# A change to a kernel

A Trainium2 kernel in Tile. Each change is traced through the code before it is run; then its result is given, and at the end why.

## The inputs

From the reference program:

~~~python
D_MODEL = 1024
BATCH = 1
SEQ = 256
DEPTH = 2
GRID_W = 64
CTX_LEN = 256
ROPE_THETA = 10000.0
NORM_EPS = 1e-6
LB_FLOOR = 1e-30
Q_BLOCK = 128
CHUNK = 64
DA_HEADS = 4
DA_QK_DIM = 64
DA_V_DIM = 2 * DA_QK_DIM
HG_HEADS = 4
HG_K_DIM = 64
HG_V_DIM = 64
GD_HEADS = 4
GD_K_DIM = 64
GD_V_DIM = 64
GD_CONV = 3
FFN_CONV = 3
D_FF = 2816
DA_QK_W = DA_HEADS * 2 * DA_QK_DIM
DA_V_W = DA_HEADS * DA_V_DIM
HG_K_W = HG_HEADS * HG_K_DIM
HG_V_W = HG_HEADS * HG_V_DIM
GD_K_W = GD_HEADS * GD_K_DIM
GD_V_W = GD_HEADS * GD_V_DIM
MIX_W = DA_V_W + HG_V_W + GD_V_W
IN_SPLIT = (DA_QK_W, DA_QK_W, DA_V_W, HG_K_W, HG_V_W, 2 * HG_K_W, HG_V_W,
            2 * GD_K_W + GD_V_W, 2 * GD_HEADS, 2 * GD_HEADS, GD_V_W)
IN_COLS = sum(IN_SPLIT)
F32 = jnp.float32
kernel_name = "hybrid_diffattn_hgrn2_gdn_convffn_dit"
_drawn_inputs = setup_inputs
def setup_inputs(seed: int = 0) -> dict:
    key = jax.random.key(seed)
    ks = jax.random.split(key, 24)
    def nrm(k, shape, s):
        return jax.random.normal(k, shape, F32) * s
    dt = jnp.exp(jax.random.uniform(ks[15], (DEPTH, 2, GD_HEADS), F32, math.log(1e-3), math.log(1e-1)))
    return {
        'x': nrm(ks[0], (BATCH, SEQ, D_MODEL), 1.0),
        'c': nrm(ks[1], (BATCH, D_MODEL), 1.0),
        'ctx': nrm(ks[2], (BATCH, CTX_LEN, D_MODEL), 1.0),
        'c_ctx': nrm(ks[3], (D_MODEL,), 1.0),
        'ada_w': nrm(ks[4], (DEPTH, D_MODEL, 6 * D_MODEL), 0.5 * D_MODEL ** -0.5),
        'ada_b': nrm(ks[5], (DEPTH, 6 * D_MODEL), 0.01),
        'norm_g': 1.0 + nrm(ks[6], (DEPTH, 4, D_MODEL), 0.02),
        'w_in': nrm(ks[7], (DEPTH, D_MODEL, IN_COLS), D_MODEL ** -0.5),
        'w_out': nrm(ks[8], (DEPTH, MIX_W, D_MODEL), MIX_W ** -0.5),
        'da_lambda': nrm(ks[9], (DEPTH, 4, DA_QK_DIM), 0.1),
        'da_subln_g': 1.0 + nrm(ks[10], (DEPTH, DA_V_DIM), 0.02),
        'hg_lb_logits': nrm(ks[11], (DEPTH, 2, HG_K_W), 0.1),
        'hg_norm_g': 1.0 + nrm(ks[12], (DEPTH, HG_V_DIM), 0.02),
        'gd_conv_w': nrm(ks[13], (DEPTH, GD_CONV, 2 * GD_K_W + GD_V_W), GD_CONV ** -0.5),
        'gd_a_log': jnp.log(jax.random.uniform(ks[14], (DEPTH, 2, GD_HEADS), F32, 1.0, 16.0)),
        'gd_dt_bias': dt + jnp.log(-jnp.expm1(-dt)),
        'gd_norm_g': 1.0 + nrm(ks[16], (DEPTH, GD_V_DIM), 0.02),
        'ffn_w_up': nrm(ks[17], (DEPTH, D_MODEL, 2 * D_FF), D_MODEL ** -0.5),
        'ffn_conv_w': nrm(ks[18], (DEPTH, FFN_CONV, 2 * D_FF), FFN_CONV ** -0.5),
        'ffn_conv_b': nrm(ks[19], (DEPTH, 2 * D_FF), 0.01),
        'ffn_w_down': nrm(ks[20], (DEPTH, D_FF, D_MODEL), D_FF ** -0.5),
    }
def setup_inputs(seed=0):
    import zlib
    import numpy as np
    out = dict(_drawn_inputs(seed))
    spreads = {}
    factors = {'norm_g': 2.873,
     'da_lambda': 4.228,
     'da_subln_g': 8.0,
     'hg_lb_logits': 8.0,
     'hg_norm_g': 8.0,
     'gd_norm_g': 8.0,
     'ffn_conv_b': 8.0}
    for name, (base, spread) in spreads.items():
        noise = np.random.default_rng([zlib.crc32(name.encode()), seed]).standard_normal(out[name].shape)
        drawn = base * np.exp(spread * noise) if base else spread * noise
        out[name] = jnp.asarray(drawn.astype(out[name].dtype))
    for name, factor in factors.items():
        out[name] = (out[name] * factor).astype(out[name].dtype)
    return out
~~~

## The kernel

This version passes the check below. Parts that the changes do not touch are left out, as marked.

~~~python
import itertools
import math
from contextlib import ExitStack
import numpy as np
import concourse.bacc as bacc
import concourse.bass as bass
import concourse.tile as tile
from concourse import mybir
from concourse.bass_utils import run_bass_kernel_spmd
F32 = mybir.dt.float32
F32R = mybir.dt.float32r
U32 = mybir.dt.uint32
AF = mybir.ActivationFunctionType
ALU = mybir.AluOpType
AX = mybir.AxisListType
PSUM = bass.MemoryType.PSUM
P = 128
D = 1024
KT = 8
DEPTH = 2
NCTX = 256
NTOK = 512
DFF = 2816
GROUPS = [(0, 8), (8, 8), (16, 6)]
EPS = 1e-6
LEVELS = 6
SPLIT = 4
POOL_LO = 3
R2, RAW, WHI, WLO = 16, 4, 3, 2
UPS, HEAD = 6, 6
RATE = 110, 110, 40, 70, 28, 24
GD_Q, GD_K, GD_V, GD_G = 0, 2, 4, 6
HG_Q, HG_G, HG_F, HG_I = 8, 10, 12, 16
DA_K, DA_V, DA_Q = 18, 22, 26
N_IN = 30
def in_columns():
    base = np.cumsum([0, 512, 512, 512, 256, 256, 512, 256, 768, 8, 8, 256])
    daq, dak, dav, hgq, hgi, hgf, hgg, gdq, ga, gb, gdg = base[:11].tolist()
    starts = [gdq + 128 * i for i in range(6)] + [gdg, gdg + 128]
    starts += [hgq, hgq + 128, hgg, hgg + 128]
    starts += [hgf + 128 * i for i in range(4)] + [hgi, hgi + 128]
    starts += [dak + 128 * i for i in range(4)]
    starts += [dav + 128 * i for i in range(4)]
    starts += [daq + 128 * i for i in range(4)]
    ab = []
    for h2 in range(2):
        for kind in (ga, gb):
            for d in range(2):
                for hp in range(2):
                    ab.append(kind + d * 4 + hp * 2 + h2)
    return starts, ab
V_OFF = {}
_n = 0
for _name, _w in (("g", 32), ("adab", 48), ("subln", 1), ("lbl", 4), ("hgn", 1), ("gdn", 1),
                  ("cw", 18), ("fw", 132), ("fb", 44), ("alog", 4), ("dt", 4)):
    V_OFF[_name] = (_n, _w)
    _n += _w
V_N = _n
C_OFF = {}
# ... lines 60 to 65 left out
C_N = _n
def constants():
    c = np.zeros((P, C_N), np.float32)
    def put(name, a):
        o, w = C_OFF[name]
        c[:, o:o + w] = a
# ... lines 72 to 74 left out
    same = (i[:, None] // 64) == (i[None] // 64)
# ... lines 76 to 92 left out
    for lev in range(LEVELS):
        b = 1 << lev
        sib = (r // (2 * b)) == (j // (2 * b))
        rl, jl = (r // b) % 2 == 0, (j // b) % 2 == 0
        hg.append(sib & (rl != jl))
    put("hgm", np.concatenate(hg, 1))
    n_freq = 16
# ... lines 100 to 107 left out
TABLES = {"le": "natural_log_exp_and_others", "silu": "silu_and_others", "sig": "sigmoid_and_others"}
def order_of(d):
    return list(range(8)) if d == 0 else [3, 2, 1, 0, 7, 6, 5, 4]
class Kernel:
    def __init__(self, ctx, tc, I, out, dbg=None):
        self.tc, self.nc, self.I, self.out, self.dbg = tc, tc.nc, I, out, dbg
        self.table, self.table_ins, self.members, self.prev_members = None, None, [], []
        E = ctx.enter_context
        self.cp = E(tc.tile_pool(name="cp", bufs=1))
        self.pool = E(tc.tile_pool(name="pool", bufs=1))
        self.ps = {n: E(tc.tile_pool(name=f"ps{n}", bufs=b, space=PSUM)) for n, b in (("d", 2), ("a", 2), ("g", 2), ("h", 2))}
        self.BUFS = {"h": 8, "g": 5, "fk": 4, "qk": 5, "kq": 2, "r2": R2, "d2": 3, "g2": 3, "h2": 4, "hv": 2, "raw": RAW, "whi": WHI, "wlo": WLO}
        self.uid = 0
        self.ring = itertools.cycle(["g"] * 5 + ["kq"] * 2 + ["fk"] * 4)
        self.memo, self.mod = {}, {}
    def nm(self, s):
        self.uid += 1
        return f"{s}_{self.uid}"
    def pg(self, tag, name, dtype=F32):
        return self.pool.tile([P, 1024], dtype, tag=tag, bufs=self.BUFS[tag], name=self.nm(name))
    def tmp(self, tag, name):
        return self.pool.tile([P, 512], F32, tag=tag, bufs=self.BUFS[tag], name=self.nm(name))
    def alt(self, n):
        return self.nc.gpsimd if n % POOL_LO == 1 else self.nc.vector
    def halves(self, tag, name):
        t = self.pg(tag, name)
        return [t[:, :512], t[:, 512:]]
    def small(self, tag, w, bufs=2):
        return self.pool.tile([P, w], F32, tag=f"s{tag}", bufs=bufs, name=self.nm("s" + tag))
    def bank(self, p, name):
        return self.ps[p].tile([P, 512], F32, tag="b", name=self.nm(name))
    def dump(self, name, ap):
        if self.dbg is not None and name in self.dbg:
            self.nc.sync.dma_start(self.dbg[name], ap)
    def _dep(self, ins, names):
        x = getattr(ins, "ins", ins)
        for n in names:
            self.tc.add_manual_dep(
                x, n, mybir.DependencyInfo(mybir.DependencyClass.NoSync, mybir.DependencyReason.DATA), reason="table order")
        return x.name
    def tables(self, want):
        if self.table == want:
            return
        ins = self.nc.scalar.preload_act_table_set(TABLES[want])
        names = list(self.members)
        if self.table_ins is not None:
            names.append(self.table_ins)
        self.table_ins = self._dep(ins, names)
        self.members = []
        self.table = want
    def act(self, out, in_, func, scale=1.0, bias=None, accum_out=None):
        want = {AF.Exp: "le", AF.Ln: "le", AF.Silu: "silu", AF.Sigmoid: "sig"}.get(func)
        kw = {}
        if bias is not None:
            kw["bias"] = bias
        if accum_out is not None:
            kw["accum_out"] = accum_out
        if want is not None:
            self.tables(want)
        ins = self.nc.scalar.activation(out, in_, func, scale=scale, **kw)
        if want is not None:
            self.members.append(self._dep(ins, [self.table_ins]))
        return ins
    def load_consts(self):
        nc = self.nc
        self.c = self.cp.tile([P, C_N], F32, name="consts")
        self.v = [self.cp.tile([P, V_N], F32, name=f"vec{l}") for l in range(DEPTH)]
        self.cT = self.cp.tile([P, KT, 2], F32, name="cT")
        self.cs = self.cp.tile([P, KT, 32], F32, name="cs")
        nc.sync.dma_start(self.cT, self.I["cT"])
        nc.sync.dma_start(self.c, self.I["consts"])
        nc.sync.dma_start(self.v[0], self.I["vec"][0])
        self.load_x(0)
        nc.vector.memset(self.cs, 0.0)
        self.act(self.cs[:, :, 0:2], self.cT, AF.Silu)
    def load_x(self, ly):
        self.x = []
        for k in range(KT):
            t = self.tmp("r2", "x")
            if ly == 0:
                self.nc.sync.dma_start(t, self.I["xT"][:, k, :])
            else:
                self.nc.sync.dma_start(t[:, NCTX:], self.xs[:, k, :])
            self.x.append(t)
    def C(self, name, a=0, b=None):
        o, w = C_OFF[name]
        return self.c[:, o + a:o + (w if b is None else b)]
    def V(self, ly, name, a=0, b=None):
        o, w = V_OFF[name]
        return self.v[ly][:, o + a:o + (w if b is None else b)]
    def load_raw(self, src, cols):
        raw = self.pg("raw", "raw")
        self.nc.sync.dma_start(raw[:, :cols], src)
        return raw
    def wload(self, src, kg=8, m=128, eng=None):
        nc = self.nc
        cols = kg * m
        raw = self.load_raw(src, cols)
        hi = self.pg("whi", "whi", F32R)
        lo = self.pg("wlo", "wlo", F32R)
        nc.scalar.copy(hi[:, :cols], raw[:, :cols])
        (eng or nc.vector).tensor_sub(lo[:, :cols], raw[:, :cols], hi[:, :cols].bitcast(F32))
        view = lambda t: t[:, :cols].rearrange("p (k m) -> p k m", m=m)
        return view(hi), view(lo)
    def dense(self, ps, w, acts, lo, hi, start=True, stop=True):
        nc = self.nc
        wh, wl = w
        n = len(acts)
        for k in range(n):
            ah, al = acts[k][:, 0, lo:hi], acts[k][:, 1, lo:hi]
            nc.tensor.matmul(ps, wh[:, k, :], ah, start=start and k == 0, stop=False)
            nc.tensor.matmul(ps, wl[:, k, :], ah, start=False, stop=False)
            nc.tensor.matmul(ps, wh[:, k, :], al, start=False, stop=stop and k == n - 1)
    def dense_gen(self, ps, w, acts, lo, hi):
        nc = self.nc
        wh, wl = w
        n = len(acts)
        for k in range(n):
            ah, al = acts[k][:, 0, lo:hi], acts[k][:, 1, lo:hi]
            nc.tensor.matmul(ps, wh[:, k, :], ah, start=k == 0, stop=False)
            nc.tensor.matmul(ps, wl[:, k, :], ah, start=False, stop=False)
            nc.tensor.matmul(ps, wh[:, k, :], al, start=False, stop=k == n - 1)
            if k % 3 == 2:
                yield
    def split_act(self, page, src, lo, hi, eng="v"):
        self.nc.scalar.copy(page[:, 0, lo:hi], src)
        e = self.nc.vector if eng == "v" else self.nc.gpsimd
        e.tensor_sub(page[:, 1, lo:hi], src, page[:, 0, lo:hi].bitcast(F32))
    def act_page(self, tag, name):
        return self.pg(tag, name, F32R).rearrange("p (s t) -> p s t", s=2)
    def ada(self, ly, blocks):
        nc = self.nc
        if ly not in self.mod:
            self.mod[ly] = self.cp.tile([P, 48, 2], F32, name=f"mod{ly}")
        mod = self.mod[ly]
        for j in blocks:
            ps = self.bank("d", "ada")
            for kc in range(4):
                w = self.load_raw(self.I["ada_w"][ly, j, kc], 1024).rearrange("p (k n) -> p k n", k=2)
                for kk in range(2):
                    k = 2 * kc + kk
                    g = k % 4
                    nc.tensor.matmul(ps[32 * g:32 * g + 32, :], self.cs[:, k, :], w[:, kk, :], start=k < 4, stop=k >= 4,
                                     tile_position=(0, 32 * g))
            st = self.tmp("d2", "adas")
            nc.vector.tensor_copy(st, ps)
            ps2 = self.bank("d", "ada2")
            for i in range(4):
                nc.tensor.transpose(ps2[:, 128 * i:128 * i + 128], st[:, i * 128:(i + 1) * 128], self.C("ident"))
            sm = self.small("adr", 8)
            nc.vector.reduce_sum(sm, ps2.rearrange("p (a g s) -> p a s g", a=4, g=4)[:, :, 0:2, :], axis=AX.X)
            nc.vector.tensor_tensor(
                mod[:, 4 * j:4 * j + 4, :], sm.rearrange("p (a s) -> p a s", s=2),
                self.V(ly, "adab", 4 * j, 4 * j + 4).unsqueeze(2).to_broadcast([P, 4, 2]), ALU.add)
    def ada_col(self, ly, piece, k, s):
        return self.mod[ly][:, piece * 8 + k, s:s + 1]
    def ada_scale(self, ly, which, half):
        key = "sc", ly, which, half
        if key not in self.memo:
            t = self.cp.tile([P, 4, 2], F32, name=f"sc{ly}_{which}_{half}")
            c = 8 * (1 if which == 0 else 4) + 4 * half
            g = self.V(ly, "g", 16 * which + 4 * half, 16 * which + 4 * half + 4).unsqueeze(2).to_broadcast([P, 4, 2])
            self.nc.vector.scalar_tensor_tensor(t, self.mod[ly][:, c:c + 4, :], 1.0, g, ALU.add, ALU.mult)
            self.memo[key] = t
        return self.memo[key]
    def ada_gate(self, ly, which):
        if ("gt", ly, which) not in self.memo:
            t = self.cp.tile([P, 8, 2], F32, name=f"gt{ly}_{which}")
            piece = 2 if which == 0 else 5
            g = self.V(ly, "g", 16 * which + 8, 16 * which + 16).unsqueeze(2).to_broadcast([P, 8, 2])
            self.nc.vector.tensor_tensor(t, self.mod[ly][:, piece * 8:piece * 8 + 8, :], g, ALU.mult)
            self.memo["gt", ly, which] = t
        return self.memo["gt", ly, which]
    def streams(self, lo):
        return [(s, 256 * s, 256 * s + 256) for s in range(2) if 256 * s >= lo]
    def sumsq_begin(self):
        return self.bank("a", "ss")
    def sumsq_add(self, ps, k, src, a, b):
        sq = self.tmp("g2", "sq")
        self.nc.scalar.activation(sq[:, a:b], src, AF.Square)
        g = k % 4
        self.nc.tensor.matmul(ps[32 * g:32 * g + 32, a:b], self.C("ones", 0, 32), sq[:, a:b], start=k < 4, stop=k >= 4,
                              tile_position=(0, 32 * g))
    def sumsq_end(self, ps, a, b):
        nc = self.nc
        s1 = self.tmp("h2", "ss1")
        nc.vector.tensor_copy(s1[:, a:b], ps[:, a:b])
        ps2 = self.bank("a", "ss2")
        nc.tensor.matmul(ps2[:, a:b], self.C("ones"), s1[:, a:b], start=True, stop=True)
        r = self.tmp("h2", "rstd")
        self.act(s1[:, a:b], ps2[:, a:b], AF.Ln, scale=1.0 / (32 * D), bias=self.C("eps"))
        self.act(r[:, a:b], s1[:, a:b], AF.Exp, scale=-0.5)
        return r
    def norm_x(self, a, b):
        ps = self.sumsq_begin()
        for k in range(KT):
            self.sumsq_add(ps, k, self.x[k][:, a:b], a, b)
        r = self.sumsq_end(ps, a, b)
        return r
    def norm_mod(self, ly, which, pages, k, r, a, b):
        nc = self.nc
        A = self.ada_scale(ly, which, k // 4)
        t = self.tmp("d2", "xn")
        for s, c, d in self.streams(a):
            if c < b:
                B = self.ada_col(ly, 0 if which == 0 else 3, k, s)
                nc.vector.scalar_tensor_tensor(t[:, c:d], self.x[k][:, c:d], A[:, k % 4, s:s + 1], r[:, c:d], ALU.mult, ALU.mult)
                hi, lo = pages[k][:, 0, c:d], pages[k][:, 1, c:d]
                nc.scalar.activation(hi, t[:, c:d], AF.Identity, bias=B)
                nc.vector.scalar_tensor_tensor(lo, t[:, c:d], B, hi.bitcast(F32), ALU.add, ALU.subtract)
    def norm_all(self, ly, which, pages, a, b):
        r = self.norm_x(a, b)
        for k in range(KT):
            self.norm_mod(ly, which, pages, k, r, a, b)
            yield
    def new_pages(self):
        return [self.act_page("h", "h") for k in range(KT)]
    def residual(self, ly, which, ys, ss, s, a, b):
        nc = self.nc
        r = self.sumsq_end(ss, a, b)
        G = self.ada_gate(ly, which)
        for k in range(KT):
            t = self.tmp("d2", "rs")
            e = nc.gpsimd if k % 2 else nc.vector
            e.tensor_mul(t[:, a:b], ys[k][:, a:b], r[:, a:b])
            nc.vector.scalar_tensor_tensor(self.x[k][:, a:b], t[:, a:b], G[:, k, s:s + 1], self.x[k][:, a:b], ALU.mult, ALU.add)
            yield
    def conv3(self, dst, ps, w3, bias):
        nc = self.nc
        n = dst.shape[1] // 256
        if bias is None:
            nc.scalar.activation(dst, ps, AF.Copy, scale=w3[1])
        else:
            nc.scalar.activation(dst, ps, AF.Identity, scale=w3[1], bias=bias)
        dv = dst.rearrange("p (s t) -> p s t", s=n)
        pv = ps.rearrange("p (s t) -> p s t", s=n)
        nc.vector.scalar_tensor_tensor(dv[:, :, 1:], pv[:, :, :255], w3[0], dv[:, :, 1:], ALU.mult, ALU.add)
        nc.vector.scalar_tensor_tensor(dv[:, :, :255], pv[:, :, 1:], w3[2], dv[:, :, :255], ALU.mult, ALU.add)
    def proj_copy(self, ly, idx, hT, lo, dst):
        w = self.wload(self.I["w_in"][ly, idx], 8, 128)
        ps = self.bank("d", "in")
        yield from self.dense_gen(ps[:, lo:], w, hT, lo, NTOK)
        self.evac(idx, dst[:, lo:], ps[:, lo:])
        yield
    def evac(self, idx, dst, src):
        if idx % 2:
            self.nc.scalar.copy(dst, src)
        else:
            self.nc.vector.tensor_copy(dst, src)
    def proj_part(self, ly, idx, hT, a, b, dst, bank="d"):
        w = self.wload(self.I["w_in"][ly, idx], 8, 128, self.alt(idx) if b - a == 256 else None)
        ps = self.bank(bank, "in")
        yield from self.dense_gen(ps[:, a:b], w, hT, a, b)
        if idx < GD_G:
            self.conv3(dst[:, a:b], ps[:, a:b], [self.V(ly, "cw", 3 * idx + j, 3 * idx + j + 1) for j in range(3)], None)
        else:
            self.evac(idx, dst[:, a:b], ps[:, a:b])
        yield
    def head_end(self, o, gcol, gate, inv_n, ones, lo, p, tag, mtag):
        nc = self.nc
        sq = self.tmp(tag, "fsq")
        nc.scalar.activation(sq[:, lo:], o[:, lo:], AF.Square)
        ps2 = self.bank(p, "fin")
        nc.tensor.matmul(ps2[:, lo:], ones, sq[:, lo:], start=True, stop=True)
        self.act(sq[:, lo:], ps2[:, lo:], AF.Ln, scale=inv_n, bias=self.C("eps"))
        self.act(sq[:, lo:], sq[:, lo:], AF.Exp, scale=-0.5)
        nc.vector.scalar_tensor_tensor(o[:, lo:], o[:, lo:], gcol, sq[:, lo:], ALU.mult, ALU.mult)
        if gate is not None:
            nc.vector.tensor_mul(o[:, lo:], o[:, lo:], gate[:, lo:])
        page = self.act_page(mtag, "mix")
        self.split_act(page, o[:, lo:], lo, NTOK, "g")
        return page
    def bmm(self, pv, L, R, items):
        for n, c in enumerate(items):
            l, r = L(c), R(c)
            for h in (0, 64):
                self.nc.tensor.matmul(pv[h:h + 64, n], l[h:h + 64], r[h:h + 64], start=True, stop=True)
    def relay(self, p, dst, srcs):
        nc = self.nc
        ps = self.bank(p, "rel")
# ... lines 388 to 394 left out
        for h in range(2):
            for q in range(2):
# ... lines 397 to 399 left out
                else:
                    nc.vector.tensor_copy(o, i)
    def gdn_gates(self, ly, ab):
        nc = self.nc
        ps = self.bank("g", "abt")
        pv = ps[:, 0:64].rearrange("p (c j) -> p c j", j=8)
        for c in range(8):
            for h2 in range(2):
                nc.tensor.matmul(pv[64 * h2:64 * h2 + 64, c, :], ab[0:16, 64 * c:64 * c + 64], self.C("ident", 8 * h2, 8 * h2 + 8)[0:16],
                                 start=True, stop=True)
        a = self.small("a", 32)
        beta = self.small("beta", 32)
        v5 = lambda t: t.rearrange("p (hp hf s c) -> p hp hf s c", hp=2, hf=2, s=2)
        for hp in range(2):
            for d in range(2):
                j = d * 2 + hp
                src = lambda j: pv[:, :, j].rearrange("p (hf c) -> p hf c", hf=2)
                nc.vector.tensor_scalar(v5(a)[:, hp, :, 1 - d, :], src(j), self.V(ly, "dt", j, j + 1), None, ALU.add)
                nc.vector.tensor_copy(v5(beta)[:, hp, :, 1 - d, :], src(4 + j))
        self.act(beta, beta, AF.Exp, scale=-1.0)
        nc.vector.tensor_scalar(beta, beta, 1.0, None, ALU.add)
# ... lines 421 to 434 left out
        ps = self.bank("g", "gc")
        pg = ps[:, 0:64]
        lv = la.rearrange("p (q s c) -> p q s c", s=2, c=4)
        for s in range(2):
            po = pg[:, 16 * s:16 * s + 16].rearrange("p (q c) -> p q c", c=4)
            for h in (0, 64):
                nc.tensor.matmul(po[h:h + 64], self.C("inc2", 64 * s, 64 * s + 64)[h:h + 64], lv[h:h + 64, :, s, :], start=True, stop=True)
        nc.tensor.matmul(pg[:, 32:64], self.C("bones"), la, start=True, stop=True)
        gc = self.small("gc", 32)
        nc.vector.tensor_copy(gc.rearrange("p (q s c) -> p s q c", s=2, c=4), pg[:, 0:32].rearrange("p (s q c) -> p s q c", s=2, c=4))
        kd = self.small("kd", 32)
        nc.vector.tensor_tensor(kd, pg[:, 32:64], gc, ALU.subtract)
        nc.vector.tensor_scalar(kd, kd, 0.0, None, ALU.min)
        self.act(kd, kd, AF.Exp)
        be = self.small("be", 32)
# ... lines 450 to 452 left out
    def gdn(self, ly, hp, G, kq, v, last, res):
# ... lines 454 to 468 left out
        for hf in range(2):
# ... lines 470 to 496 left out
            N = X[:, 0:256]
# ... lines 498 to 522 left out
                def joint(c0, c1, bit0):
                    ap = MT[:, 256 * bit0 + 64 * c0:256 * bit0 + 64 * c0 + 1]
                    return bass.AP(tensor=ap.tensor, offset=ap.offset,
                                   ap=[list(ap.ap[0]), [2 * b, (c1 - c0) * 32 // b], [b + (256 if bit0 == 0 else -256), 2], [1, b]])
# ... lines 527 to 549 left out
            U, wT, kt, Sst = X, pC[:, 512:1024], bk, MT
            def scaled(dst, src, n):
                nc.gpsimd.tensor_tensor(s4(dst), two(src), sel(n).rearrange("p (s c) -> p s c", s=2).unsqueeze(3).to_broadcast([P, 2, 4, 64]), ALU.mult)
            scaled(bk, ktok, "be")
# ... lines 554 to 564 left out
            def pair(t, i):
                ap = t[:, 64 * (3 - i):64 * (3 - i) + 1]
                return bass.AP(tensor=ap.tensor, offset=ap.offset, ap=[list(ap.ap[0]), [64 + 128 * i, 2], [1, 64]])
# ... lines 568 to 609 left out
    def hgrn_lb(self):
        nc = self.nc
        l = [self.V(i, "lbl") for i in range(DEPTH)]
        m, e0, e1, s, r = (self.small(f"lb{i}", 4, 1) for i in range(5))
        nc.vector.tensor_tensor(m, l[0], l[1], ALU.max)
        nc.vector.tensor_sub(e0, l[0], m)
        nc.vector.tensor_sub(e1, l[1], m)
        self.act(e0, e0, AF.Exp)
        self.act(e1, e1, AF.Exp)
        nc.vector.tensor_add(s, e0, e1)
        nc.vector.reciprocal(r, s)
        nc.vector.tensor_mul(e0, e0, r)
        nc.vector.tensor_mul(e1, e1, r)
        self.lbs = []
        for ly in range(DEPTH):
            lb = self.cp.tile([P, 4], F32, name=f"lb{ly}")
            om = self.cp.tile([P, 4], F32, name=f"om{ly}")
            fl = self.cp.tile([P, 4], F32, name=f"fl{ly}")
            if ly == 0:
                nc.vector.tensor_sub(lb, e0, e0)
            else:
                nc.vector.tensor_add(lb, e0, e1)
                nc.vector.tensor_sub(lb, lb, e0)
            nc.vector.tensor_scalar(om, lb, -1.0, 1.0, ALU.mult, ALU.add)
            nc.vector.tensor_scalar(fl, lb, 1e-30, None, ALU.max)
            self.lbs.append((om, fl))
# ... lines 636 to 651 left out
    def hgrn(self, ly, hp, FK, hi, q, gate, last, res):
        nc = self.nc
        w0 = 4 if last else 0
        lo = 64 * w0
# ... lines 656 to 678 left out
        def scores(kk, qq):
            ps = self.bank("h", "hs")
            self.bmm(wk(ps)[:, w0:], kk, qq, range(w0, 8))
            return ps
        ps = scores(lambda w: kd[:, 64 * w:64 * w + 64], lambda w: q[:, 64 * w:64 * w + 64])
        nc.scalar.copy(Stot[:, lo:], ps[:, lo:])
        yield
        for lev in range(LEVELS):
            b = 1 << lev
            nb = 512 // b
            def joint(t, a, e):
                ap = t[:, 0, a:e]
                return bass.AP(tensor=ap.tensor, offset=ap.offset,
                               ap=[list(ap.ap[0]), [2 * b, (e - a) // (2 * b)], [512 + b, 2], [1, b]])
# ... lines 693 to 697 left out
            T = Tl[lev]
            def tot(a, first):
                s0, i0, step = (0, 2 * (a // (2 * b)) + 1, nb - 1) if first else (1, 2 * (a // (2 * b)) + 1, -nb - 1)
                ap = T[:, s0, i0:i0 + 1]
                return bass.AP(tensor=ap.tensor, offset=ap.offset,
                               ap=[list(ap.ap[0]), [2, (NTOK - a) // (2 * b)], [step, 2], [0, b]])
# ... lines 704 to 740 left out
    def da_lambda(self, ly):
        nc = self.nc
        lam_init = 0.8 - 0.6 * math.exp(-0.3 * ly)
        lt = self.tmp("d2", "lam")
        nc.sync.dma_start(lt[:, :256], self.I["lam"][ly])
        l = lt[:, :256].rearrange("p (a b d) -> p a b d", a=2, b=2)
        pr = lt[:, 256:384].rearrange("p (a d) -> p a d", a=2)
# ... lines 748 to 751 left out
        nl = self.cp.tile([P, 1], F32, name=f"nlam{ly}")
        nc.vector.tensor_sub(nl, s[:, 1:2], s[:, 0:1])
        nc.vector.tensor_scalar(nl, nl, -lam_init, None, ALU.add)
        gs = self.cp.tile([P, 1], F32, name=f"subg{ly}")
        nc.vector.tensor_scalar(gs, self.V(ly, "subln"), 1.0 - lam_init, None, ALU.mult)
        return nl, gs
    def da_values(self, dv):
        ps = self.bank("a", "vt")
        for tt in range(4):
            self.nc.tensor.transpose(ps[:, 128 * tt:128 * tt + 128], dv[:, 128 * tt:128 * tt + 128], self.C("ident"))
        vt = self.pool.tile([P, 512], F32, tag="vt", bufs=2, name=self.nm("vt"))
        self.nc.scalar.copy(vt, ps)
        return vt
    def rope(self, t):
        nc = self.nc
        t = t[:, NCTX:]
        ps = self.bank("a", "rope")
        nc.tensor.matmul(ps[:, :256], self.C("perm"), t, start=True, stop=True)
        r = self.tmp("d2", "rope")[:, :256]
        nc.vector.tensor_tensor(r, ps[:, :256], self.C("sin"), ALU.mult)
        nc.vector.tensor_tensor(t, t, self.C("cos"), ALU.mult)
        nc.vector.tensor_tensor(t, t, r, ALU.add)
    def da(self, ly, h, q, k, vt, nl, gs, last, res):
        nc = self.nc
        lo = NCTX if last else 0
        o = self.tmp("r2", "do")
        for s, a, b in self.streams(lo):
            nk = 2 if s == 0 else 4
            wts = []
            for qt in range(2):
                e, rc = [], []
                for m in range(2):
                    ps = self.bank("a", "sc")
                    nc.tensor.matmul(ps[:, :128 * nk], q[64 * m:64 * m + 64, a + 128 * qt:a + 128 * qt + 128],
                                     k[64 * m:64 * m + 64, :128 * nk], start=True, stop=True)
                    mx = self.small("mx", 1, 4)
                    nc.vector.reduce_max(mx, ps[:, :128 * nk], axis=AX.X)
# ... lines 789 to 792 left out
                    nc.vector.reciprocal(sm, sm)
                    e.append(em)
                    rc.append(sm)
                nc.vector.tensor_tensor(rc[1], rc[1], nl, ALU.mult)
                nc.vector.tensor_scalar(e[0], e[0], rc[0], None, ALU.mult)
# ... lines 798 to 803 left out
                nc.scalar.copy(wt[:, :128 * nk], pt[:, :128 * nk])
                wts.append(wt)
                yield
            po = self.bank("a", "do")
# ... lines 808 to 812 left out
            yield
        res[h] = self.head_end(o, gs, None, 1.0 / 128, self.C("ones"), lo, "a", "r2", "qk")
        yield
    def weave(self, *lists, until=None):
        gens = [[g, n, 0.0] for g, n in lists]
        stop = lists[until][0] if until is not None else None
        while gens:
            x = min(gens, key=lambda x: x[2])
            try:
                next(x[0])
                x[2] += 1.0 / x[1]
            except StopIteration:
                gens.remove(x)
                if x[0] is stop:
                    return
    def mixers(self, ly, hT, last, pending):
        nc = self.nc
        qlo = NCTX if last else 0
        ab = self.tmp("r2", "ab")
        kq = [self.pg("kq", "kq").rearrange("p (s t) -> p s t", s=2) for hp in range(2)]
        gv = [self.tmp("r2", "gv") for hp in range(2)]
        gg, hg, hq = [[None] * 2 for i in range(3)]
        hf = [None] * 4
        R = {}
        tiles = []
        for hp in range(2):
            tiles += [(GD_K + hp, kq[hp][:, 0, :]), (GD_Q + hp, kq[hp][:, 1, :]), (GD_V + hp, gv[hp])]
        late = [(base + i, (l, i)) for base, l, n in ((HG_F, hf, 4), (HG_Q, hq, 2), (HG_G, hg, 2), (GD_G, gg, 2)) for i in range(n)]
        banks = iter("aahh" if ly == 0 else "")
        def part(idx, dst, a, b, bank="d"):
            if a >= qlo or idx // 2 not in (GD_Q // 2, GD_G // 2, HG_Q // 2, HG_G // 2):
                if isinstance(dst, tuple):
                    l, i = dst
                    if l[i] is None:
                        l[i] = self.tmp("r2", "raw")
                    dst = l[i]
                yield from self.proj_part(ly, idx, hT, a, b, dst, bank)
        def head(a, b, more):
            w = self.wload(self.I["w_ab"][ly], 8, 16)
            ps = self.bank("g", "ab")
            self.dense(ps[0:16, a:b], w, hT, a, b)
            nc.vector.tensor_copy(ab[0:16, a:b], ps[0:16, a:b])
            yield
            for n, (idx, dst) in enumerate(tiles + more):
                yield from part(idx, dst, a, b, "d" if n < 2 else next(banks, "d"))
        def tail():
            for n, (idx, dst) in enumerate(late):
                yield from part(idx, dst, NCTX if last and n < 4 else qlo if n >= 4 else 0, NTOK)
        if last:
            self.weave((head(0, NCTX, late[:4]), HEAD * 3), (pending, 16))
            self.weave((head(NCTX, NTOK, []), 1))
        else:
            self.weave((head(0, NTOK, []), 1))
        for idx, dst in tiles:
            l = qlo if idx // 2 == GD_Q // 2 else 0
            self.act(dst[:, l:], dst[:, l:], AF.Silu)
        G = self.gdn_gates(ly, ab)
        nl, gs = self.da_lambda(ly)
        mix = {}
        def gd():
            for hp in range(2):
                go = {}
                yield from self.gdn(ly, hp, G, kq[hp], gv[hp], last, go)
                mix[6 + hp] = self.head_end(go[hp], self.V(ly, "gdn"), gg[hp], 1.0 / 64, self.C("bones"), qlo, "g", "r2", "g")
                yield
        gd = gd()
        self.weave((tail(), 30), (gd, RATE[5]), until=0)
        for t in hq + hg + gg:
            self.act(t[:, qlo:], t[:, qlo:], AF.Silu)
        FK = self.hgrn_gates(ly, hf)
        vts = {}
        def in_proj():
            seq = [("hi", HG_I, i, 0) for i in range(2)]
            for i in range(4):
                seq += [("dk", DA_K, i, 0), ("dv", DA_V, i, 0), ("dq", DA_Q, i, qlo)]
            for n, base, i, lo in seq:
                if n == "dk":
                    page = self.pg("qk", "qk")
                t = {"dk": lambda: page[:, :512], "dq": lambda: page[:, 512:]}.get(n, lambda: self.tmp("r2", "raw"))()
                yield from self.proj_copy(ly, base + i, hT, lo, t)
                if n in ("dk", "dq"):
                    self.rope(t)
                elif n == "dv":
                    vts[i] = self.da_values(t)
                R[n, i] = t
            R["done"] = True
        def hgr(hp):
            while "done" not in R:
                yield
            yield from self.hgrn(ly, hp, FK[hp], R["hi", hp], hq[hp], hg[hp], last, mix)
        def att():
            for h in range(4):
                while ("dq", h) not in R:
                    yield
                yield from self.da(ly, h, R["dq", h], R["dk", h], vts[h], nl, gs, last, mix)
        gens = [(in_proj(), RATE[0]), (gd, RATE[1]), (hgr(0), RATE[2]), (hgr(1), RATE[2] - 1), (att(), RATE[3])]
        if ly == 0:
            gens.append((self.ada_gen([(0, j) for j in range(4, 12)] + [(1, j) for j in range(12)]), RATE[4]))
        self.weave(*gens)
        return [mix[i] for i in range(8)]
    def ada_gen(self, blocks):
        for ly, j in blocks:
            self.ada(ly, [j])
            yield
    def out_proj(self, ly, mix, ss, a, b):
        for m in range(KT):
            w = self.wload(self.I["w_out"][ly, m], eng=self.alt(m))
            ps = self.bank("d", "op")
            self.dense(ps[:, a:b], w, mix, a, b)
            self.nc.vector.tensor_copy(self.ys[m][:, a:b], ps[:, a:b])
            self.sumsq_add(ss, m, ps[:, a:b], a, b)
            yield
    def sub_end(self, ly, which, ss, s, a, b, pages):
        yield from self.residual(ly, which, self.ys, ss, s, a, b)
        if pages is not None:
            yield from self.norm_all(ly + which, 1 - which, pages, a, b)
    def sub_layer(self, ly, which, lo, work, pages):
        chain = None
        for s, a, b in self.streams(lo):
            ss = self.sumsq_begin()
            gens = [(work(ss, a, b), KT)]
            if chain is not None:
                gens.append((chain, 16))
            self.weave(*gens)
            chain = self.sub_end(ly, which, ss, s, a, b, pages)
        return chain
    def ffn_up(self, ly, f, half, hT, a, b, u):
        ft = half * 22 + f
        w = self.wload(self.I["w_up"][ly, ft], eng=self.alt(half) if b - a == 256 else None)
        ps = self.bank("d", "up")
        self.dense(ps[:, a:b], w, hT, a, b)
        self.conv3(u[:, a:b], ps[:, a:b], [self.V(ly, "fw", 3 * ft + j, 3 * ft + j + 1) for j in range(3)],
                   self.V(ly, "fb", ft, ft + 1))
    def ffn_gate(self, us, lo):
        self.act(us[0][:, lo:], us[0][:, lo:], AF.Silu)
        self.nc.gpsimd.tensor_mul(us[0][:, lo:], us[0][:, lo:], us[1][:, lo:])
        page = self.act_page(next(self.ring), "gT")
        self.split_act(page, us[0][:, lo:], lo, NTOK, "g")
        return page
    def ffn(self, ly, hT, lo, pending):
        nc = self.nc
        ys = None
        if lo:
            self.weave((pending, 1))
        for gi, (f0, fn) in enumerate(GROUPS):
            gT = []
            f = f0
            if gi == 0 and lo == 0:
                us = [self.halves("qk", "u") for i in range(SPLIT)]
                def part(a, b):
                    for i in range(SPLIT):
                        for half in range(2):
                            self.ffn_up(ly, i, half, hT, a, b, us[i][half])
                            yield
                self.weave((part(0, NCTX), UPS), (pending, 16))
                self.weave((part(NCTX, NTOK), 1))
                gT = [self.ffn_gate(u, lo) for u in us]
                f = SPLIT
            for f in range(f, f0 + fn):
                us = self.halves("qk", "u")
                for half in range(2):
                    self.ffn_up(ly, f, half, hT, lo, NTOK, us[half])
                gT.append(self.ffn_gate(us, lo))
            if ys is None:
                ys = self.ys = [self.tmp("r2", "yf") for m in range(KT)]
            def down(ss, a, b):
                for m in range(KT):
                    w = self.wload(self.I[f"w_down{gi}"][ly, m], fn, eng=self.alt(m) if b - a == 256 else None)
                    ps = self.bank("d", "dn")
                    self.dense(ps[:, a:b], w, gT, a, b)
                    if gi == 0:
                        nc.vector.tensor_copy(ys[m][:, a:b], ps[:, a:b])
                    else:
                        nc.vector.tensor_tensor(ys[m][:, a:b], ys[m][:, a:b], ps[:, a:b], ALU.add)
                    if ss is not None:
                        self.sumsq_add(ss, m, ys[m][:, a:b], a, b)
                    yield
            if gi < len(GROUPS) - 1:
                self.weave((down(None, lo, NTOK), 1))
            else:
                pages = self.new_pages() if ly == 0 else None
                return pages, self.sub_layer(ly, 1, lo, down, pages)
    def run(self):
        nc = self.nc
        self.xs = nc.dram_tensor("x_spill", (P, KT, 256), F32, kind="Internal").ap()
        self.load_consts()
        r = self.norm_x(0, NTOK)
        hT = self.new_pages()
        for h in range(2):
            self.ada(0, [h, h + 2])
            for k in range(4 * h, 4 * h + 4):
                self.norm_mod(0, 0, hT, k, r, 0, NTOK)
        nc.sync.dma_start(self.v[1], self.I["vec"][1])
        self.hgrn_lb()
        pending = None
        for ly in range(DEPTH):
            last = ly == DEPTH - 1
            lo = NCTX if last else 0
            if ly:
                pending = self.spill(pending)
            mix = self.mixers(ly, hT, last, pending)
            self.load_x(ly)
            for i, p in enumerate(mix):
                self.dump(f"mix{i}_{ly}", p.bitcast(F32))
            hT = self.new_pages()
            self.ys = [self.tmp("r2", "y") for m in range(KT)]
            pending = self.sub_layer(ly, 0, lo, lambda ss, a, b: self.out_proj(ly, mix, ss, a, b), hT)
            hT, pending = self.ffn(ly, hT, lo, pending)
        for k, _ in enumerate(pending):
            nc.sync.dma_start(self.out[:, k, :], self.x[k][:, NCTX:])
    def spill(self, chain):
        for n, _ in enumerate(chain):
            if n < KT:
                self.nc.sync.dma_start(self.xs[:, n, :], self.x[n][:, NCTX:])
            yield
def pack(inp):
    f = lambda a: np.ascontiguousarray(np.asarray(a, dtype=np.float32))
    A = {}
    x, ctx = f(inp["x"])[0], f(inp["ctx"])[0]
    tok = np.concatenate([ctx, x], 0)
    A["xT"] = f(tok.reshape(NTOK, KT, P).transpose(2, 1, 0))
    cc = np.stack([f(inp["c_ctx"]), f(inp["c"])[0]], -1)
    A["cT"] = f(cc.reshape(KT, P, 2).transpose(1, 0, 2))
    A["consts"] = constants()
    starts, ab = in_columns()
    w = f(inp["w_in"]).reshape(DEPTH, KT, P, -1)
    A["w_in"] = f(np.stack([w[..., s:s + 128] for s in starts], 1).transpose(0, 1, 3, 2, 4)).reshape(DEPTH, N_IN, P, 1024)
    A["w_ab"] = f(w[..., ab].transpose(0, 2, 1, 3)).reshape(DEPTH, P, 128)
    w = f(inp["w_out"]).reshape(DEPTH, KT, P, KT, P)
    A["w_out"] = f(w.transpose(0, 3, 2, 1, 4)).reshape(DEPTH, KT, P, 1024)
    w = f(inp["ffn_w_up"]).reshape(DEPTH, KT, P, 44, P)
    A["w_up"] = f(w.transpose(0, 3, 2, 1, 4)).reshape(DEPTH, 44, P, 1024)
    w = f(inp["ffn_w_down"]).reshape(DEPTH, 22, P, KT, P)
    for gi, (f0, fn) in enumerate(GROUPS):
        A[f"w_down{gi}"] = f(w[:, f0:f0 + fn].transpose(0, 3, 2, 1, 4)).reshape(DEPTH, KT, P, fn * P)
    w = f(inp["ada_w"]).reshape(DEPTH, 4, 2, P, 12, 512)
    A["ada_w"] = f(w.transpose(0, 4, 1, 3, 2, 5)).reshape(DEPTH, 12, 4, P, 1024)
    v = np.zeros((DEPTH, P, V_N), np.float32)
    def put(ly, name, a):
        o, wd = V_OFF[name]
        v[ly, :, o:o + wd] = a
    cols = lambda a: np.asarray(a).reshape(-1, P).T
    for ly in range(DEPTH):
        put(ly, "g", cols(inp["norm_g"][ly]))
        put(ly, "adab", cols(inp["ada_b"][ly]))
        put(ly, "subln", cols(inp["da_subln_g"][ly]))
        put(ly, "lbl", cols(inp["hg_lb_logits"][ly]))
        put(ly, "hgn", np.tile(np.asarray(inp["hg_norm_g"][ly]), 2)[:, None])
        put(ly, "gdn", np.tile(np.asarray(inp["gd_norm_g"][ly]), 2)[:, None])
        put(ly, "cw", np.asarray(inp["gd_conv_w"][ly]).reshape(3, 6, P).transpose(2, 1, 0).reshape(P, 18))
        put(ly, "fw", np.asarray(inp["ffn_conv_w"][ly]).reshape(3, 44, P).transpose(2, 1, 0).reshape(P, 132))
        put(ly, "fb", cols(inp["ffn_conv_b"][ly]))
        for name, src in (("alog", "gd_a_log"), ("dt", "gd_dt_bias")):
            a = np.asarray(inp[src][ly]).reshape(2, 2, 2)
            put(ly, name, np.concatenate([np.broadcast_to(a[:, :, h2].reshape(1, 4), (64, 4)) for h2 in range(2)], 0))
    A["vec"] = v
    A["lam"] = f(np.broadcast_to(f(inp["da_lambda"]).reshape(DEPTH, 1, 256), (DEPTH, P, 256)))
    return A
def build(nc, tc, I, out, dbg=None):
    with ExitStack() as ctx:
        Kernel(ctx, tc, I, out, dbg).run()
def kernel(**inputs):
    arrays = pack(inputs)
    nc = bacc.Bacc("TRN2", target_bir_lowering=False, num_devices=1)
    I = {n: nc.dram_tensor(n, a.shape, mybir.dt.from_np(a.dtype), kind="ExternalInput").ap() for n, a in arrays.items()}
    out = nc.dram_tensor("outT", (P, KT, 256), F32, kind="ExternalOutput").ap()
    with tile.TileContext(nc) as tc:
        build(nc, tc, I, out)
    r = run_bass_kernel_spmd(nc, [arrays], core_ids=[0])
    y = r.results[0]["outT"]
    return np.ascontiguousarray(np.transpose(y, (2, 1, 0))).reshape(1, 256, D)
~~~

## The check

Each version is built for the chip and then run in the instruction-level simulator with its race detector on. The run must end, and the outputs must be finite and agree with the reference within bounds. A version can fail by a data race, a semaphore race, a deadlock, NaN or inf, wrong values, a read of memory that it has not written, or a refusal by the build. The simulator fills memory that was never written with NaN and refuses most reads of bytes that still belong to an earlier tile. Tile gives a tile its slot at its first write; tiles of one tag take their slots in the order in which the code first writes them, while other ready work may be reordered; a deadlock over slots is found when the kernel is built. The race detector takes semaphore waits and drains, with what follows from them, as order. Queue order serves between TensorE's matmuls and transposes, except in the row-tile case below; on another engine it does not order a compute instruction's write after an earlier compute instruction's read, whatever the distance. It also counts as data races, when nothing orders them, two engines on one PSUM bank and 32-partition quadrant, reads included; two matmuls from different row tiles of one tiling mode into one bank and quadrant; and two Pool instructions in which different Q7 cores both read or both write the same 16 partitions, the cores being counted from each operand's start partition. A wait on an engine's compute instruction covers its earlier compute instructions. Most reads of SBUF or PSUM bytes last written under another tensor's name are refused, padding included.

## Change 1, to the kernel above

~~~diff
--- before.py
+++ after.py
@@ -26,6 +26,7 @@
 LEVELS = 6
 SPLIT = 4
 POOL_LO = 3
+EARLY = 2
 R2, RAW, WHI, WLO = 16, 4, 3, 2
 UPS, HEAD = 6, 6
 RATE = 110, 110, 40, 70, 28, 24
@@ -195,29 +196,29 @@
     def V(self, ly, name, a=0, b=None):
         o, w = V_OFF[name]
         return self.v[ly][:, o + a:o + (w if b is None else b)]
-    def load_raw(self, src, cols):
-        raw = self.pg("raw", "raw")
+    def load_raw(self, src, cols, tag="raw"):
+        raw = self.pg(tag, "raw")
         self.nc.sync.dma_start(raw[:, :cols], src)
         return raw
-    def wload(self, src, kg=8, m=128, eng=None):
+    def wload(self, src, kg=8, m=128, eng=None, tags=("raw", "whi", "wlo")):
         nc = self.nc
         cols = kg * m
-        raw = self.load_raw(src, cols)
-        hi = self.pg("whi", "whi", F32R)
-        lo = self.pg("wlo", "wlo", F32R)
+        raw = self.load_raw(src, cols, tags[0])
+        hi = self.pg(tags[1], "whi", F32R)
+        lo = self.pg(tags[2], "wlo", F32R)
         nc.scalar.copy(hi[:, :cols], raw[:, :cols])
         (eng or nc.vector).tensor_sub(lo[:, :cols], raw[:, :cols], hi[:, :cols].bitcast(F32))
         view = lambda t: t[:, :cols].rearrange("p (k m) -> p k m", m=m)
         return view(hi), view(lo)
-    def dense(self, ps, w, acts, lo, hi, start=True, stop=True):
+    def dense(self, ps, w, acts, lo, hi, k0=0, k1=None):
         nc = self.nc
         wh, wl = w
         n = len(acts)
-        for k in range(n):
+        for k in range(k0, n if k1 is None else k1):
             ah, al = acts[k][:, 0, lo:hi], acts[k][:, 1, lo:hi]
-            nc.tensor.matmul(ps, wh[:, k, :], ah, start=start and k == 0, stop=False)
+            nc.tensor.matmul(ps, wh[:, k, :], ah, start=k == 0, stop=False)
             nc.tensor.matmul(ps, wl[:, k, :], ah, start=False, stop=False)
-            nc.tensor.matmul(ps, wh[:, k, :], al, start=False, stop=stop and k == n - 1)
+            nc.tensor.matmul(ps, wh[:, k, :], al, start=False, stop=k == n - 1)
     def dense_gen(self, ps, w, acts, lo, hi):
         nc = self.nc
         wh, wl = w
@@ -235,7 +236,7 @@
         e.tensor_sub(page[:, 1, lo:hi], src, page[:, 0, lo:hi].bitcast(F32))
     def act_page(self, tag, name):
         return self.pg(tag, name, F32R).rearrange("p (s t) -> p s t", s=2)
-    def ada(self, ly, blocks):
+    def ada(self, ly, blocks, tags=("raw",)):
         nc = self.nc
         if ly not in self.mod:
             self.mod[ly] = self.cp.tile([P, 48, 2], F32, name=f"mod{ly}")
@@ -243,7 +244,7 @@
         for j in blocks:
             ps = self.bank("d", "ada")
             for kc in range(4):
-                w = self.load_raw(self.I["ada_w"][ly, j, kc], 1024).rearrange("p (k n) -> p k n", k=2)
+                w = self.load_raw(self.I["ada_w"][ly, j, kc], 1024, tags[kc % len(tags)]).rearrange("p (k n) -> p k n", k=2)
                 for kk in range(2):
                     k = 2 * kc + kk
                     g = k % 4
@@ -354,9 +355,9 @@
             self.nc.scalar.copy(dst, src)
         else:
             self.nc.vector.tensor_copy(dst, src)
-    def proj_part(self, ly, idx, hT, a, b, dst, bank="d"):
+    def proj_part(self, ly, idx, hT, a, b, dst):
         w = self.wload(self.I["w_in"][ly, idx], 8, 128, self.alt(idx) if b - a == 256 else None)
-        ps = self.bank(bank, "in")
+        ps = self.bank("d", "in")
         yield from self.dense_gen(ps[:, a:b], w, hT, a, b)
         if idx < GD_G:
             self.conv3(dst[:, a:b], ps[:, a:b], [self.V(ly, "cw", 3 * idx + j, 3 * idx + j + 1) for j in range(3)], None)
@@ -838,23 +839,47 @@
         for hp in range(2):
             tiles += [(GD_K + hp, kq[hp][:, 0, :]), (GD_Q + hp, kq[hp][:, 1, :]), (GD_V + hp, gv[hp])]
         late = [(base + i, (l, i)) for base, l, n in ((HG_F, hf, 4), (HG_Q, hq, 2), (HG_G, hg, 2), (GD_G, gg, 2)) for i in range(n)]
-        banks = iter("aahh" if ly == 0 else "")
-        def part(idx, dst, a, b, bank="d"):
+        def part(idx, dst, a, b):
             if a >= qlo or idx // 2 not in (GD_Q // 2, GD_G // 2, HG_Q // 2, HG_G // 2):
                 if isinstance(dst, tuple):
                     l, i = dst
                     if l[i] is None:
                         l[i] = self.tmp("r2", "raw")
                     dst = l[i]
-                yield from self.proj_part(ly, idx, hT, a, b, dst, bank)
+                yield from self.proj_part(ly, idx, hT, a, b, dst)
+        def finish(idx, dst, ps, a, b):
+            if idx is None:
+                nc.vector.tensor_copy(ab[0:16, a:b], ps[0:16, a:b])
+            elif idx < GD_G:
+                self.conv3(dst[:, a:b], ps[:, a:b], [self.V(ly, "cw", 3 * idx + j, 3 * idx + j + 1) for j in range(3)], None)
+            else:
+                self.evac(idx, dst[:, a:b], ps[:, a:b])
         def head(a, b, more):
             w = self.wload(self.I["w_ab"][ly], 8, 16)
             ps = self.bank("g", "ab")
             self.dense(ps[0:16, a:b], w, hT, a, b)
-            nc.vector.tensor_copy(ab[0:16, a:b], ps[0:16, a:b])
+            finish(None, None, ps, a, b)
             yield
             for n, (idx, dst) in enumerate(tiles + more):
-                yield from part(idx, dst, a, b, "d" if n < 2 else next(banks, "d"))
+                yield from part(idx, dst, a, b)
+        def first():
+            todo = [(None, None, "g")] + [(idx, dst, p) for (idx, dst), p in zip(tiles, "hhaadd")][:EARLY]
+            run = []
+            for n, (idx, dst, p) in enumerate(todo):
+                kg, m = (8, 16) if idx is None else (8, 128)
+                src = self.I["w_ab"][ly] if idx is None else self.I["w_in"][ly, idx]
+                w = self.wload(src, kg, m, tags=("qk", "fk", "qk") if n % 2 else ("fk", "qk", "fk"))
+                ps = self.bank(p, "in")
+                out = ps[0:m, :]
+                self.dense(out, w, hT, 0, NTOK, 0, 4)
+                run.append((idx, dst, ps, out, w))
+            pending()
+            for idx, dst, ps, out, w in run:
+                self.dense(out, w, hT, 0, NTOK, 4)
+                finish(idx, dst, ps, 0, NTOK)
+            yield
+            for idx, dst in tiles[EARLY:]:
+                yield from part(idx, dst, 0, NTOK)
         def tail():
             for n, (idx, dst) in enumerate(late):
                 yield from part(idx, dst, NCTX if last and n < 4 else qlo if n >= 4 else 0, NTOK)
@@ -862,7 +887,7 @@
             self.weave((head(0, NCTX, late[:4]), HEAD * 3), (pending, 16))
             self.weave((head(NCTX, NTOK, []), 1))
         else:
-            self.weave((head(0, NTOK, []), 1))
+            self.weave((first(), 1))
         for idx, dst in tiles:
             l = qlo if idx // 2 == GD_Q // 2 else 0
             self.act(dst[:, l:], dst[:, l:], AF.Silu)
@@ -998,13 +1023,16 @@
         self.load_consts()
         r = self.norm_x(0, NTOK)
         hT = self.new_pages()
-        for h in range(2):
-            self.ada(0, [h, h + 2])
+        def mods(h):
+            self.ada(0, [h, h + 2], ("raw", "g"))
             for k in range(4 * h, 4 * h + 4):
                 self.norm_mod(0, 0, hT, k, r, 0, NTOK)
-        nc.sync.dma_start(self.v[1], self.I["vec"][1])
-        self.hgrn_lb()
-        pending = None
+        def rest():
+            mods(1)
+            nc.sync.dma_start(self.v[1], self.I["vec"][1])
+            self.hgrn_lb()
+        mods(0)
+        pending = rest
         for ly in range(DEPTH):
             last = ly == DEPTH - 1
             lo = NCTX if last else 0
~~~

### Trace

**Step 1. The hunks in order.**
- `EARLY = 2`: a Python constant.
- `load_raw`, `wload`: pool tags become parameters, with the old ones as defaults.
- `dense`: `start`/`stop` arguments give way to a k range `k0, k1`.
- `ada`: weight pages take `tags[kc % len(tags)]`, default `("raw",)`.
- `proj_part`, `part`: the bank argument goes; always bank pool "d".
- `mixers`: `banks` removed; `finish` added; `head` calls it; `first` added, using tags fk and qk and PSUM pools g and h, and calling `pending()` midway.
- Layer 0 calls `first()` in place of `head(0, NTOK, [])`.
- `run`: `mods(h)` with tags raw/g; `mods(0)` runs at once, while `rest` (mods(1), the vec[1] load, `hgrn_lb`) is passed as `pending`.

**Step 2. Does the todo list hold what is meant?** In `[(None, None, "g")] + [...][:EARLY]` the slice binds to the second list. The list is (None, None, g), (GD_K+0 = 2, kq[0][:,0,:], h), (GD_Q+0 = 0, kq[0][:,1,:], h). The rest, `tiles[EARLY:]`, is GD_V+0, GD_K+1, GD_Q+1, GD_V+1. Together these are all six tiles, each once. In layer 0 `qlo` is 0, so `part` skips none.

**Step 3. Are the k halves a correct accumulation?** First call: k0=0, k1=4, so k=0..3, with `start=k == 0` true on the very first matmul only; `stop` compares with n-1 = 7 and stays false. Second call: k0=4, k1=None gives range(4, 8), start false throughout, stop true on the last matmul at k=7. Each output gets 24 matmuls in the old order. Printed callers pass five positional arguments and no start or stop, so the signature serves them. A call in the omitted `hgrn_gates` cannot be seen.

**Step 4. Can anything clear the bits while the groups are open?** The PSUM page says a first matmul clears its whole bank in the quadrants written. The three groups sit in one g bank and two h banks, each its own tile. Between the halves, `rest` issues matmuls only in `ada`, on `self.bank("d", ...)`, and transposes there too. `hgrn_lb` as printed has no matmul; the range left out after `self.lbs.append` covers `hgrn_gates`. The three groups are in different banks from one another, so none clears another.

**Step 5. Who writes hT[0..3] before the first half?** `mods(0)` runs `ada(0, [0, 2])`. Block j writes mod columns 4j..4j+3: columns 0–3 (shift k=0..3) and 8–11 (scale). `ada_scale(0, 0, 0)` reads c=8..11 and `ada_col` reads 0..3. `norm_mod` then fills both parts of pages 0..3 over both streams, 0–255 and 256–511. `dense(..., 0, 4)` reads pages 0..3 only. `mods(1)` runs blocks 1 and 3: columns 4–7 and 12–15; half 1 reads c=12..15. Pages 4..7 are written by `pending()` ahead of `self.dense(out, w, hT, 0, NTOK, 4)` in code order, so Tile sees a normal read after write. Pages 4..7 have slots available: tag h has 8.

**Step 6. Can fk and qk run out?** n=0 (fk, qk, fk): raw0 in fk, hi0 in qk, lo0 in fk. n=1 (qk, fk, qk): raw1 qk, hi1 fk, lo1 qk. n=2 (fk, qk, fk): raw2 fk, hi2 qk, lo2 fk.
fk has 4 slots and 5 tiles: raw0, lo0, hi1, raw2, then lo2. The fifth needs raw0's slot, whose last readers are the n=0 `nc.scalar.copy` and `tensor_sub`. Neither waits on anything later, so the slot returns. lo0 and hi1 stay until the second half without blocking that.
qk has 5 slots and 4 tiles: hi0, raw1, lo1, hi2. It fits.
Does `rest` need fk or qk while hi/lo are held? Of the SBUF tags it uses raw, g, d2, adr, the five `lb{i}` tags of `hgrn_lb` and cp, plus h pages. No cycle arises.

**Step 7. The g tag in `ada`.** Each block takes kc=0, 2 from raw and kc=1, 3 from g; the first two blocks make four g pages and the next two four more. Five slots rotate, each freed after two matmuls. No other g page is live. The page is F32, 1024 wide, fully loaded by the DMA.

**Step 8. Other live tiles stretched across `first`.** r (tag h2, 4 slots) must survive to norm_mod k=7; s1 and r are the only two made and nothing in `first` before `pending()` uses h2. Tag r2: 8 x tiles, then ab and two gv make 11 of 16. d2 has 3 slots, taken by adas and xn in turn and released each time. Bank pool d has 2: `ps` and `ps2` in `ada`, with no group from `first` held there. Pool h has exactly 2, both held; its next printed user is `hgrn`, after `finish` has drained them.

**Step 9. Shapes and partial pages.** For w_ab: cols = 8·16 = 128; raw, hi and lo are written and read in [:, :128] only. `out = ps[0:16, :]` matches 16 stationary columns. `finish(None, ...)` reads ps[0:16, 0:512], all written. For idx 2 and 0, both < GD_G, `conv3` gets the [P,512] view, n=2, with the same `cw` columns 3·idx+j as `proj_part`. The copy on VectorE and the activation on ScalarE read PSUM, legal for both. The new SBUF subtractions run on VectorE, no GpSimd.

**Step 10. Is anything from `rest` needed sooner?** `self.v[1]` is loaded before `hgrn_lb` reads `lbl` of layer 1. `self.lbs` is needed in `hgrn_gates`, after the weave. The `silu` acts on tiles also follow, and `tables` chains Exp before Silu by code order. The Copy activation in `conv3` needs no switch: the ScalarE page puts it in every set. For ly=1 `pending` is the chain returned by `ffn`, and `spill` wraps it; `rest` is called once.

**Step 11. Removed banks.** Layer 0's later tiles now use d rather than a and h. Two d banks alternate, each evacuated within its own `part`. Only overlap is lost. No new tag is added, so SBUF does not grow.

**Step 12. Weighing.** Nothing found breaks a value, an order or a slot. The riskiest new access is lo2 taking a fifth fk tile while older ones are held across `pending()`; it is closed by `tensor_sub(lo..., raw..., hi...)` of n=0 being raw0's last reader. Next is the open PSUM group, closed by `ps = self.bank("d", "ada")` keeping `rest` elsewhere. The omitted lines of `hgrn_gates` leave a small remainder. The forecast is a pass.

Verdict before the run: it passes the check (chance of passing: 92 in 100).

### Result

The version passed the check.

## Why change 1 passed

A near version deadlocked:

~~~text
DeadlockException: Deadlock detected!
Tile ada_66_288 (needed by I-291, InstMatmult from kernel.py::251) is waiting for a slot of tag 'b' of pool 'psd' (bufs=2); all of that tag's slots are held by in_61_256, in_65_275.
Tile raw_91_443 (needed by I-444, InstDMACopy from kernel.py::201) is waiting for a slot of tag 'raw' of pool 'pool' (bufs=4); all of that tag's slots are held by raw_67_289, raw_69_297, raw_75_316, raw_77_324.
If the tiles on a line above must be live at the same time, raise bufs= for their tag or give some of them another tag.
  line 1107, in kernel: with tile.TileContext(nc) as tc:
~~~

From that version to this one:

~~~diff
--- before.py
+++ after.py
@@ -864,5 +864,5 @@
                 yield from part(idx, dst, a, b)
         def first():
-            todo = [(None, None, "g")] + [(idx, dst, p) for (idx, dst), p in zip(tiles, "ddaahh")][:EARLY]
+            todo = [(None, None, "g")] + [(idx, dst, p) for (idx, dst), p in zip(tiles, "hhaadd")][:EARLY]
             run = []
             for n, (idx, dst, p) in enumerate(todo):
~~~

The weak place is `pending()` inside `first`, called while three accumulation groups are half done. Their banks cannot be released until `finish`, which comes after the call. `rest` runs `ada`, and that needs two tiles through `self.bank("d", ...)`, a pool of 2.

The string `"hhaadd"` with `EARLY = 2` puts the two projection groups in pool h; the `w_ab` group is in g by its own entry `(None, None, "g")`. Pool d therefore stays free for `ps` and `ps2`.

The near version differs only in that string. With `"ddaahh"` both groups take d, and the message names them: `in_61_256` and `in_65_275` hold psd, and `ada_66_288` waits. The groups need pages 4..7, which `mods(1)` writes only after `ada`, so the wait closes on itself. The second line likely follows from it: four raw pages wait for matmuls of the stuck `ada`, and `raw_91_443` gets no slot.

The rule, from the message and the code: a slot held across a call must not be one that the call needs before the holder can finish. Tile refuses such a program while building, so nothing of it reaches a chip.

The trace in hindsight. The forecast was right. Steps 4 and 8 decided it: `rest` uses `self.bank("d", ...)` and pool d has "no group from `first` held there". Step 12 ranked the fk slot above this bank; the near run shows the bank choice to be fatal when altered, while the fk account (five tiles, four slots, raw0 released early) also recounts correctly.

Step 3 is false in "Printed callers pass five positional arguments": the two calls in `first` pass seven and six. Its conclusion stands.

Steps 3, 4 and 12 left a remainder on omitted lines around `hgrn_gates`; the pass settles that for the simulator.

To carry over. When a change runs other work between the halves of an open accumulation group, list the PSUM pool and page tags that the group holds and check that the inserted work does not need one of the slots so held before the group can close.
